# A change to a kernel

A Trainium2 kernel in Tile. Each change is traced through the code before it is run; then its result is given, and at the end why.

## The inputs

From the reference program:

~~~python
D_MODEL = 1024
BATCH = 1
SEQ = 256
DEPTH = 2
MEM_LEN = 256
HEAD_DIM = 64
SELF_WIDTH = 3 * D_MODEL // 4
N_MOBA_HEADS = SELF_WIDTH // HEAD_DIM
N_DIFF_HEADS = SELF_WIDTH // (2 * HEAD_DIM)
N_MEM_HEADS = 4
MEM_WIDTH = N_MEM_HEADS * HEAD_DIM
A_IN = 3 * SELF_WIDTH + MEM_WIDTH
B_IN = SELF_WIDTH + MEM_WIDTH
D_FF = 4 * D_MODEL
MOBA_BLOCK = 256
MOBA_TOPK = 3
Q_BLOCK = 128
MOBA_Q_CHUNK = 32
ROPE_THETA = 10000.0
EPS = 1e-6
NEG = -1e30
N_A_LAYERS = DEPTH // 2
N_B_LAYERS = DEPTH - N_A_LAYERS
N_HEADS = 16
HEAD_DIM_2 = D_MODEL // N_HEADS
D_FF_2 = ((8 * D_MODEL // 3 + 127) // 128) * 128
CONV_WIDTH = 3
CHUNK = 64
N_A_LAYERS_2 = DEPTH // 2
N_B_LAYERS_2 = DEPTH - N_A_LAYERS_2
RMS_EPS = 1e-6
FORGET_BIAS = 3.0
_drawn_inputs = setup_inputs
def setup_inputs(seed=0):
    out = dict(first_inputs(seed))
    for name, value in second_inputs(seed + 1).items():
        if name != "x":
            out[name + "_2"] = value
    return out
def setup_inputs(seed=0):
    import zlib
    import numpy as np
    out = dict(_drawn_inputs(seed))
    spreads = {}
    factors = {'a_lambda': 4.633,
     'a_subln': 2.685,
     'a_mem_norm': 8.0,
     'kv_norm': 6.894,
     'b_norm_attn': 8.0,
     'b_mem_norm': 8.0,
     'b_norm_mlp': 3.401,
     'fox_pre_g_2': 2.785}
    for name, (base, spread) in spreads.items():
        noise = np.random.default_rng([zlib.crc32(name.encode()), seed]).standard_normal(out[name].shape)
        drawn = base * np.exp(spread * noise) if base else spread * noise
        out[name] = __import__('jax').numpy.asarray(drawn.astype(out[name].dtype))
    for name, factor in factors.items():
        out[name] = (out[name] * factor).astype(out[name].dtype)
    return out
~~~

## The kernel

This version passes the check below.

~~~python
import math
from contextlib import ExitStack
import numpy as np
import concourse.bass as bass
import concourse.tile as tile
from concourse import mybir
F32 = mybir.dt.float32
F32R = mybir.dt.float32r
AF = mybir.ActivationFunctionType
ALU = mybir.AluOpType
PSUM = bass.MemoryType.PSUM
S, D, P = 256, 1024, 128
NT = S // P
KC = D // P
SELF_W = 768
F1 = 4 * D
F2 = ((8 * D // 3 + 127) // 128) * 128
H2 = 16
NEG = -1e30
EPS = 1e-6
LAM_INIT = 0.8 - 0.6 * math.exp(-0.3 * 0)
C_ID = 0
C_COS = C_ID + P
C_SIN = C_COS + 128
C_MASK = C_SIN + 128
C_STRICT = C_MASK + 256
C_TRI = C_STRICT + 256
C_ONE = C_TRI + P
C_N = C_ONE + 256
def const_table():
    c = np.zeros((P, C_N), np.float32)
    i = np.arange(P)
    c[:, C_ID:C_ID + P] = np.eye(P)
    half = 32
    inv = (1.0 / (np.float32(10000.0) ** (np.arange(half, dtype=np.float32) / half))).astype(np.float32)
    ang = np.arange(S, dtype=np.float32)[:, None] * inv[None, :]
    cos, sin = np.cos(ang).astype(np.float32), np.sin(ang).astype(np.float32)
    for t in range(NT):
        cc, ss = cos[t * P:(t + 1) * P], sin[t * P:(t + 1) * P]
        ct, st = np.concatenate([cc, cc], 1), np.concatenate([-ss, ss], 1)
        o = t * 64
        c[:, C_COS + o:C_COS + o + 64] = ct
        c[:, C_SIN + o:C_SIN + o + 64] = st
    c[:, C_MASK + P:C_MASK + 2 * P] = np.where(i[None, :] <= i[:, None], 0.0, NEG)
    c[:, C_STRICT + P:C_STRICT + 2 * P] = np.where(i[None, :] < i[:, None], 0.0, NEG)
    c[:, C_TRI:C_TRI + P] = np.where(i[:, None] <= i[None, :], 1.0, 0.0)
    c[:, C_ONE:C_ONE + 256] = 1.0
    return c
def body(ctx, tc, d, out):
    nc = tc.nc
    mm = nc.tensor.matmul
    act = nc.scalar.activation
    V = nc.vector
    cst = ctx.enter_context(tc.tile_pool(name="cst", bufs=1))
    wp = ctx.enter_context(tc.tile_pool(name="wp", bufs=1))
    ap_ = ctx.enter_context(tc.tile_pool(name="act", bufs=1))
    sm = ctx.enter_context(tc.tile_pool(name="sm", bufs=4))
    pp = ctx.enter_context(tc.tile_pool(name="pp", bufs=1, space=PSUM))
    O_BUFS = 2
    W_BUFS, RAW_BUFS, A_BUFS, T_BUFS, E_BUFS = 8, 3, 6, 3, 5
    nc.scalar.preload_act_table_set("natural_log_exp_and_others")
    def t512(name):
        return ap_.tile([P, 512], F32, name=name, tag="ev", bufs=E_BUFS)
    def a512(name, tag="at"):
        return ap_.tile([P, 512], F32, name=name, tag=tag, bufs=A_BUFS if tag == "at" else T_BUFS)
    def o256():
        return ap_.tile([P, 256], F32, name="on", tag="on", bufs=O_BUFS)
    def acc_tile(i=0):
        tag = ("acc", "pt", "po")[i]
        return pp.tile([P, 512], F32, name="acc", tag=tag, bufs=1 if i else 2)
    def tp_tile(tag="ht"):
        return pp.tile([P, 4, P], F32, name="tp", tag=tag, bufs=2 if tag == "ht" else 1)
    def sc_tile():
        return pp.tile([P, 512], F32, name="sc", tag="sc", bufs=2)
    def bc_row(ap1d, n):
        return bass.AP(tensor=ap1d.tensor, offset=ap1d.offset, ap=[[0, P], [1, n]])
    def gbc(ap1d):
        g = ap_.tile([P, D], F32, name="gb", tag="gb", bufs=1)
        with tc.issue_after(pows[3].ins):
            nc.gpsimd.dma_start(g, bc_row(ap1d, D))
        return g
    mem = ap_.tile([P, NT, D], F32, name="mem", tag="vt", bufs=1)
    x = cst.tile([P, NT, D], F32, name="x")
    con = cst.tile([P, C_N], F32, name="con")
    gr0, gr1 = t512("gr0"), t512("gr1")
    early = ["b_mem_norm", "a_norm_attn"]
    late = ["a_norm_mlp", "kv_norm", "b_norm_attn", "b_norm_mlp", "sb_pre_g_2", "kv_norm_g_2", "fox_pre_g_2",
            ("ffn_pre_g_2", 0), ("ffn_pre_g_2", 1)]
    def vec(n):
        if isinstance(n, tuple):
            return d[n[0]][n[1]]
        a = d[n]
        return a if len(a.shape) == 1 else a[0]
    def load_rows(dst, src, t):
        for c in range(2):
            cs = slice(c * 512, (c + 1) * 512)
            nc.sync.dma_start(dst[:, t, cs], src[0, t * P:(t + 1) * P, cs])
    load_rows(mem, d["mem"], 0)
    nc.scalar.dma_start(con[:, :P], d["con"][:, :P])
    nc.gpsimd.dma_start(gr0[:KC, :P], vec("a_mem_norm").rearrange("(c p) -> c p", p=P))
    ident = con[:, C_ID:C_ID + P]
    junk = cst.tile([P, 512], mybir.dt.bfloat16, name="junk")
    mhalf = cst.tile([P, 8], F32, name="mhalf")
    V.memset(mhalf, -0.5)
    gain = {}
    def to_columns(rows, n, dst):
        tp = tp_tile()
        nc.tensor.transpose(tp[:, 0, :n], rows[:n, :P], ident[:n, :n])
        V.tensor_copy(dst, tp[:, 0, :n])
    def gain_columns(rows, names, tag):
        g = cst.tile([P, len(names) * KC], F32, name=tag)
        to_columns(rows, len(names) * KC, g)
        for i, n in enumerate(names):
            gain[n] = g[:, i * KC:(i + 1) * KC]
    def load(kcs, segs):
        n = sum(s[2] for s in segs)
        r = wp.tile([P, 2048], F32, name="raw", tag="raw", bufs=RAW_BUFS)
        rv = r[:, :len(kcs) * n].rearrange("p (k n) -> p k n", n=n)
        o = 0
        for w, c0, m, _ in segs:
            wv = w.rearrange("(k p) n -> p k n", p=P)
            nc.sync.dma_start(rv[:, :, o:o + m], wv[:, kcs[0]:kcs[-1] + 1, c0:c0 + m])
            o += m
        return rv
    def split(rv, kcs, segs):
        K, n = rv.shape[1], rv.shape[2]
        per = 1 if n > 512 else 2
        res = []
        for k0 in range(0, K, per):
            k1 = min(K, k0 + per)
            hi = wp.tile([P, 1024], F32R, name="whi", tag="whi", bufs=W_BUFS)
            lo = wp.tile([P, 1024], F32R, name="wlo", tag="wlo", bufs=W_BUFS)
            hv = hi[:, :(k1 - k0) * n].rearrange("p (k n) -> p k n", n=n)
            lv = lo[:, :(k1 - k0) * n].rearrange("p (k n) -> p k n", n=n)
            if segs[0][3] is None:
                act(hv, rv[:, k0:k1], AF.Copy)
                V.tensor_tensor(lv, rv[:, k0:k1], hv.bitcast(F32), op=ALU.subtract)
            else:
                for k in range(k0, k1):
                    o = 0
                    for i, (_, _, m, g) in enumerate(segs):
                        if i + 1 < len(segs) and segs[i + 1][3] is g:
                            continue
                        e = sum(s[2] for s in segs[:i + 1])
                        gk = g[:, kcs[k]:kcs[k] + 1]
                        act(hv[:, k - k0, o:e], rv[:, k, o:e], AF.Copy, scale=gk)
                        V.scalar_tensor_tensor(lv[:, k - k0, o:e], rv[:, k, o:e], gk,
                                               hv[:, k - k0, o:e].bitcast(F32), op0=ALU.mult, op1=ALU.subtract)
                        o = e
            for k in range(k0, k1):
                res.append((hv[:, k - k0], lv[:, k - k0]))
        return res
    def weights(segs, between=None, after=()):
        pieces = [(0, 4), (4, 8)] if between is None else [(0, 2), (2, 4), (4, 8)]
        raw = []
        for a, b in pieces:
            kcs = list(range(a, b))
            raw.append((load(kcs, segs), kcs, segs))
            if between is not None and a == 0:
                between()
        with ExitStack() as order:
            for i in after:
                order.enter_context(tc.issue_after(i.ins))
            return [h for r in raw for h in split(*r)]
    def rows(w, k):
        segs = [(w, 0, D, None)]
        return split(load([k, k + 1], segs), [k, k + 1], segs)
    def mm3(acc, a, b, start, stop):
        mm(acc, lhsT=a[0], rhs=b[0], start=start, stop=False)
        mm(acc, lhsT=a[0], rhs=b[1], start=False, stop=False)
        mm(acc, lhsT=a[1], rhs=b[0], start=False, stop=stop)
    pows = []
    def power(ms, n):
        r = sm.tile([P, n], F32, name="rstd", bufs=6)
        pows.append(nc.gpsimd.tensor_tensor(r, ms, mhalf[:, :n], op=ALU.pow))
        return r
    def rstd_of(ss, n, width, scale):
        ms = sm.tile([P, n], F32, name="ms")
        q = scale ** -2
        V.tensor_scalar(ms, ss, q / width, q * EPS, op0=ALU.mult, op1=ALU.add)
        return power(ms, n)
    def row_rstd(lo, hi):
        ss = sm.tile([P, 2], F32, name="ss")
        for c, src in enumerate((lo, hi)):
            act(junk, src, AF.Square, accum_out=ss[:, c:c + 1])
        m0 = sm.tile([P, 1], F32, name="m0")
        V.tensor_scalar(m0, ss[:, 0:1], 1.0 / D, EPS, op0=ALU.mult, op1=ALU.add)
        ms = sm.tile([P, 1], F32, name="ms1")
        V.scalar_tensor_tensor(ms, ss[:, 1:2], 1.0 / D, m0, op0=ALU.mult, op1=ALU.add)
        return power(ms, 1)
    def x_rstd(t, src=None):
        src = x if src is None else src
        return row_rstd(src[:, t, :512], src[:, t, 512:])
    def yT_tiles():
        y = ap_.tile([P, KC, 2, S], F32R, name="yT", tag="yT", bufs=2)
        return y[:, :, 0], y[:, :, 1], y
    def to_T(dst, t, y, c0, g=None):
        n = y.shape[1] // P
        tp = tp_tile()
        for i in range(n):
            nc.tensor.transpose(tp[:, i, :], y[:, i * P:(i + 1) * P], ident)
        ts = slice(t * P, (t + 1) * P)
        if g is None:
            h, l = dst[0][:, c0:c0 + n, ts], dst[1][:, c0:c0 + n, ts]
            last = (act(h, tp[:, :n], AF.Copy),
                    V.tensor_tensor(l, tp[:, :n], h.bitcast(F32), op=ALU.subtract))
        else:
            for i in range(n):
                h, l = dst[0][:, c0 + i, ts], dst[1][:, c0 + i, ts]
                gk = g[:, c0 + i:c0 + i + 1]
                last = (act(h, tp[:, i], AF.Copy, scale=gk),
                        V.scalar_tensor_tensor(l, tp[:, i], gk, h.bitcast(F32), op0=ALU.mult, op1=ALU.subtract))
        return last
    def row_T(dst, t, xt, g=None, scale=None):
        for c in range(2):
            y = xt[:, c * 512:(c + 1) * 512]
            if scale is not None:
                ys = t512("y")
                V.tensor_scalar(ys, y, scale, None, op0=ALU.mult)
                y = ys
            last = to_T(dst, t, y, 4 * c, g)
        return last
    def tslice(yT, k, t):
        return (yT[0][:, k, t * P:(t + 1) * P], yT[1][:, k, t * P:(t + 1) * P])
    def mm_rows(acc, yT, t, ws):
        for k in range(KC):
            h = tslice(yT, k, t)[0]
            mm(acc, lhsT=h, rhs=ws[k][0], start=k == 0, stop=False)
            mm(acc, lhsT=h, rhs=ws[k][1], start=False, stop=False)
        for k in range(KC):
            mm(acc, lhsT=tslice(yT, k, t)[1], rhs=ws[k][0], start=False, stop=k == KC - 1)
    def proj(yT, segs, evac, ws=None):
        projs(yT, [(segs, evac)], None if ws is None else [ws])
    def projs(yT, parts, ws=None, after=()):
        if ws is None:
            ws = [weights(segs, after=after if i else ()) for i, (segs, _) in enumerate(parts)]
        for t in range(NT):
            for (segs, evac), w in zip(parts, ws):
                acc = acc_tile()[:, :sum(s[2] for s in segs)]
                mm_rows(acc, yT, t, w)
                evac(t, acc)
    def columns_T(acc, yT, ws, o):
        for k in range(KC):
            mm3(acc, tuple(h[:, o:o + P] for h in ws[k]), (yT[0][:, k, :], yT[1][:, k, :]), k == 0, k == KC - 1)
    def along_rows(rs):
        tp = tp_tile()
        for t in range(NT):
            nc.tensor.transpose(tp[:, t, :], rs[t].to_broadcast([P, P]), ident)
        R = cst.tile([P, S], F32, name="R", tag="R")
        V.tensor_copy(R, tp[:, :NT])
        return R
    def eighth(r):
        r8 = sm.tile([P, 1], F32, name="r8")
        V.tensor_scalar(r8, r, 0.125, None, op0=ALU.mult)
        return r8
    def rope(acc, t, r, dst):
        n = acc.shape[1]
        h = n // 64
        a = acc.rearrange("p (h s e) -> p h s e", s=2, e=32)
        cb, sb = C_COS + t * 64, C_SIN + t * 64
        cos = con[:, cb:cb + 64][:, None, :].to_broadcast([P, h, 64])
        t1, t2 = t512("rp1")[:, :n], t512("rp2")[:, :n]
        t2v = t2.rearrange("p (h s e) -> p h s e", s=2, e=32)
        V.scalar_tensor_tensor(t1.rearrange("p (h e) -> p h e", e=64), acc.rearrange("p (h e) -> p h e", e=64), r,
                               cos, op0=ALU.mult, op1=ALU.mult)
        for s in range(2):
            sn = con[:, sb + 32 * s:sb + 32 * s + 32][:, None, :].to_broadcast([P, h, 32])
            V.scalar_tensor_tensor(t2v[:, :, s], a[:, :, 1 - s], r, sn, op0=ALU.mult, op1=ALU.mult)
        V.tensor_tensor(dst, t1, t2, op=ALU.add)
    def heads_T(z, dst, t, p0):
        n = z.shape[1] // P
        tp = tp_tile()
        for i in range(n):
            nc.tensor.transpose(tp[:, i, :], z[:, i * P:(i + 1) * P], ident)
        act(dst[p0 // 4][:, p0 % 4:p0 % 4 + n, t * P:(t + 1) * P], tp[:, :n], AF.Copy)
    def scores(qs, ks, t, nk):
        n = len(qs[0])
        svs = [pairs(sc_tile(), nk, n) for _ in qs]
        for i in range(n):
            for sv, q, k in zip(svs, qs, ks):
                mm(sv[:, i], lhsT=q[i][:, t * P:(t + 1) * P], rhs=k[i][:, :nk], start=True, stop=True)
        return svs
    def row_scores(qT, kT, pr, t, nk, n=2):
        def heads(x):
            return [[x[pr // 4][c * 64:(c + 1) * 64, pr % 4 + j] for j in range(n)] for c in range(2)]
        return scores(heads(qT), heads(kT), t, nk)
    def pairs(tile_, nk, n=2):
        return tile_[:, :n * nk].rearrange("p (c k) -> p c k", c=n)
    def softmax_p(sv, causal, nk):
        n = sv.shape[1]
        p = pairs(a512("e"), nk, n)
        sums = sm.tile([P, n], F32, name="sums")
        nm = sm.tile([P, n], F32, name="nm")
        if causal:
            m = con[:, C_MASK + 256 - nk:C_MASK + 256]
            src = p
            for c in range(n):
                V.tensor_tensor_reduce(out=src[:, c], in0=sv[:, c], in1=m, scale=1.0, scalar=-3.0e38,
                                       op0=ALU.add, op1=ALU.max, accum_out=nm[:, c:c + 1])
        else:
            V.tensor_reduce(out=nm, in_=sv, op=ALU.max, axis=mybir.AxisListType.X)
            src = sv
        nn = sm.tile([P, n], F32, name="nn")
        V.tensor_scalar(nn, nm, -1.0, None, op0=ALU.mult)
        for c in range(n):
            act(p[:, c], src[:, c], AF.Exp, bias=nn[:, c:c + 1], accum_out=sums[:, c:c + 1])
        r = sm.tile([P, n], F32, name="rs")
        V.reciprocal(r, sums)
        return p, r
    def blocks_T(blocks):
        n = len(blocks)
        tp = tp_tile("pt")
        for i, b in enumerate(blocks):
            nc.tensor.transpose(tp[:, i, :], b, ident)
        pT = a512("pT", "pT")[:, :n * P].rearrange("p (n k) -> p n k", k=P)
        act(pT, tp[:, :n], AF.Copy)
        return pT
    def soft(sv, causal, nk):
        p, r = softmax_p(sv, causal, nk)
        for c in range(sv.shape[1]):
            V.tensor_scalar(p[:, c], p[:, c], r[:, c:c + 1], None, op0=ALU.mult)
        return p
    def weights_T(p, nk):
        return blocks_T([p[:, c, b * P:(b + 1) * P] for c in range(p.shape[1]) for b in range(nk // P)])
    def out_T(oT, t, o, c0):
        n = o.shape[1]
        h, l = (oT[i][:, c0:c0 + n, t * P:(t + 1) * P] for i in range(2))
        act(h, o, AF.Copy)
        V.tensor_tensor(l, o, h.bitcast(F32), op=ALU.subtract)
    def stick(sv, causal, nk):
        n = sv.shape[1]
        a, b = pairs(a512("ka"), nk, n), pairs(a512("kb"), nk, n)
        m = con[:, C_STRICT + 256 - nk:C_STRICT + 256][:, None, :].to_broadcast([P, n, nk])
        one = con[:, C_ONE:C_ONE + nk]
        V.tensor_tensor(a, sv, m, op=ALU.add)
        act(b, a, AF.Abs)
        act(b, b, AF.Exp, scale=-1.0)
        act(b, b, AF.Ln, bias=1.0)
        V.scalar_tensor_tensor(b, a, 0.0, b, op0=ALU.max, op1=ALU.add)
        for c in range(n):
            V.tensor_tensor_scan(out=b[:, c, ::-1], data0=one, data1=b[:, c, ::-1], initial=0.0,
                                 op0=ALU.mult, op1=ALU.add)
        V.tensor_tensor(a, a, b, op=ALU.subtract)
        act(a, a, AF.Exp)
        return a
    def quad(qT, kT, vcol, pr, t, causal, oT, c0, weigh=soft, n=2):
        nk = (t + 1) * P if causal else S
        nb = nk // P
        pTs = [weights_T(weigh(sv, causal, nk), nk) for sv in row_scores(qT, kT, pr, t, nk, n)]
        o = tp_tile("ht")
        for j in range(n):
            for b in range(nb):
                for c in range(2):
                    mm(o[c * 64:(c + 1) * 64, j], lhsT=vcol(b, 2 * (pr + j) + c), rhs=pTs[c][:, j * nb + b],
                       start=b == 0, stop=b == nb - 1)
        out_T(oT, t, o[:, :n], c0)
    def qk_tiles():
        return ([ap_.tile([P, 4, S], F32, name="qT", tag=f"q{i}", bufs=1) for i in range(2)],
                [ap_.tile([P, 4, S], F32, name="kT", tag=f"k{i}", bufs=1) for i in range(2)],
                ap_.tile([P, NT, D], F32, name="vt", tag="vt", bufs=1))
    def copy_to(dst, acc, scale):
        act(dst, acc, AF.Copy, scale=scale)
    class OutProj:
        def __init__(self, oT, w, order):
            self.oT, self.w, self.order, self.ws = oT, w, order, {}
        def run(self, t):
            a = [acc_tile(c + 1 if t else 0) for c in range(2)]
            todo = [(k, c) for k in self.order[:4] for c in range(2)] + [(k, c) for c in range(2) for k in self.order[4:]]
            for k, c in todo:
                if k not in self.ws:
                    k2 = k // 2 * 2
                    self.ws[k2], self.ws[k2 + 1] = rows(self.w, k2)
                b = tuple(h[:, c * 512:(c + 1) * 512] for h in self.ws[k])
                mm3(a[c], tslice(self.oT, k, t), b, k == self.order[0], k == self.order[-1])
            return a
    def add_residual(t, a, scale=None):
        for c in range(2):
            xs = x[:, t, c * 512:(c + 1) * 512]
            if scale is None:
                V.tensor_tensor(xs, a[c], xs, op=ALU.add)
            else:
                V.scalar_tensor_tensor(xs, a[c], scale, xs, op0=ALU.mult, op1=ALU.add)
    def add_post(t, a, g, then=None):
        r = row_rstd(a[0], a[1])
        ys = []
        for c in range(2):
            y = t512("py")
            V.tensor_tensor(y, a[c], g[:, c * 512:(c + 1) * 512], op=ALU.mult)
            ys.append(y)
        for c in range(2):
            xs = x[:, t, c * 512:(c + 1) * 512]
            V.scalar_tensor_tensor(xs, ys[c], r, xs, op0=ALU.mult, op1=ALU.add)
            if then is not None:
                then(t, c)
    n_u, last_gelu = [0], []
    def u_split(u):
        n_u[0] += 1
        hl = ap_.tile([P, 2, 512], F32R, name="u", tag=("q0", "q1", "k0", "k1")[n_u[0] % 4], bufs=1)
        hi, lo = hl[:, 0], hl[:, 1]
        act(hi, u, AF.Copy)
        V.tensor_tensor(lo, u, hi.bitcast(F32), op=ALU.subtract)
        return hi, lo
    def up_pair(yT, ws, o, j):
        s = t512("s")
        for i in range(2):
            b = sc_tile() if j == 0 else pp.tile([P, 512], F32, name="up", tag="ht", bufs=2)
            cs = slice(o + i * P, o + (i + 1) * P)
            for k in range(KC):
                mm(b, lhsT=ws[k][0][:, cs], rhs=yT[2][:, k].rearrange("p a s -> p (a s)"), start=k == 0, stop=False)
            for k in range(KC):
                mm(b[:, :S], lhsT=ws[k][1][:, cs], rhs=yT[0][:, k], start=False, stop=k == KC - 1)
            si = s[:, i * S:(i + 1) * S]
            act(si, b[:, S:], AF.Copy)
            V.tensor_tensor(si, b[:, :S], si, op=ALU.add)
        return s
    def up_tokens(yT, ws, f):
        pair = [None, None]
        for t in range(NT):
            acc = acc_tile()
            mm_rows(acc, yT, t, ws)
            ut = t512("ut")
            act(ut, acc, f)
            tp = tp_tile()
            for i in range(4):
                nc.tensor.transpose(tp[:, i, :], ut[:, i * P:(i + 1) * P], ident)
            for j in range(2):
                if t == 0:
                    pair[j] = t512("ur")
                pv = pair[j].rearrange("p (i s) -> p i s", s=S)
                act(pv[:, :, t * P:(t + 1) * P], tp[:, 2 * j:2 * j + 2], AF.Copy)
        return pair
    class Down:
        def __init__(self, w, n, finish, keep=3):
            self.w, self.n, self.finish, self.keep = w, n, finish, keep
            self.pend, self.accs = [], None
        def put(self, u, j):
            self.pend.append((u, j))
            if len(self.pend) > 1 and self.pend[0][1] < self.n - self.keep:
                self.go([self.pend.pop(0)])
        def go(self, items, last=False):
            if self.accs is None:
                self.accs = [[acc_tile(c + 1 if t else 0) for c in range(2)] for t in range(NT)]
            ws = [rows(self.w, 2 * j) for _, j in items]
            for t in range(NT):
                todo = [(u, j, wd, i, c) for (u, j), wd in zip(items, ws) for i in range(2) for c in range(2)]
                if last and t:
                    todo.sort(key=lambda e: e[4])
                for u, j, wd, i, c in todo:
                    o = i * S + t * P
                    a = (u[0][:, o:o + P], u[1][:, o:o + P])
                    b = tuple(h[:, c * 512:(c + 1) * 512] for h in wd[i])
                    mm3(self.accs[t][c], a, b, j == 0 and i == 0, j == self.n - 1 and i == 1)
                if last:
                    self.finish(t, self.accs[t])
        def end(self):
            self.go(self.pend, last=True)
    def mlp(yT, w_up, w_down, finish):
        dn = Down(w_down, F1 // 256, finish)
        for g in range(F1 // 512):
            ws = weights([(w_up, g * 512, 512, None)])
            rs = up_tokens(yT, ws, AF.Copy) if g == 0 else [None, None]
            for j in range(2):
                r = up_pair(yT, ws, j * 256, j) if rs[j] is None else rs[j]
                u = t512("u")
                V.scalar_tensor_tensor(u, r, 0.0, r, op0=ALU.max, op1=ALU.mult)
                dn.put(u_split(u), g * 2 + j)
        dn.end()
    def conv_ffn(yT, w_up, cw, cb, w_down, finish, chain):
        nch = F2 // P
        dn = Down(w_down, nch // 2, finish)
        for g in range(nch // 2):
            ws = weights([(w_up, g * 256, 256, None), (w_up, F2 + g * 256, 256, None)],
                         after=chain if g == 1 else ())
            hs = up_tokens(yT, ws, AF.Copy) if g == 0 else [None, None]
            cs = []
            for j in range(2):
                s = hs[j]
                if s is None:
                    s = up_pair(yT, ws, j * 256, j)
                h = t512("cv")
                for i in range(2):
                    ch = j * nch + 2 * g + i
                    hi, pi = h[:, i * S:(i + 1) * S], s[:, i * S:(i + 1) * S]
                    act(hi, pi, AF.Identity, scale=cw(2, ch), bias=cb(ch))
                    for tap, sh in ((1, 1), (0, 2)):
                        V.scalar_tensor_tensor(hi[:, sh:], pi[:, :S - sh], cw(tap, ch), hi[:, sh:],
                                               op0=ALU.mult, op1=ALU.add)
                cs.append(h)
            u = cs[0]
            last_gelu[:] = [act(u, u, AF.Gelu_apprx_tanh)]
            V.tensor_tensor(u, u, cs[1], op=ALU.mult)
            dn.put(u_split(u), g)
        dn.end()
    mkT, mv = {}, {}
    mT = yT_tiles()
    row_T(mT, 0, mem[:, 0])
    gain_columns(gr0, ["a_mem_norm"], "g_first")
    mr = []
    def kv_segs(l):
        return [(d[l + "_w_mem_kv"][0], 0, 512, gain[l + "_mem_norm"])]
    def mem_kv(l, ws=None):
        mkT[l] = [cst.tile([P, 2, S], F32, name="mkT" + l)]
        mv[l] = cst.tile([P, NT, 256], F32, name="mv" + l)
        def ev(t, acc):
            mk = t512("mk")
            copy_to(mk[:, :256], acc[:, :256], mr[t])
            copy_to(mv[l][:, t], acc[:, 256:], mr[t])
            heads_T(mk[:, :256], mkT[l], t, 0)
        proj(mT, kv_segs(l), ev, ws)
    def mem_attend(l, qmT, t, oT):
        quad(qmT, mkT[l], lambda b, h: mv[l][:, b, h * 64:(h + 1) * 64], 0, t, False, oT, 6)
    ws = weights(kv_segs("a"), lambda: load_rows(mem, d["mem"], 1))
    for i, n in enumerate(early):
        nc.sync.dma_start(gr1[i * KC:(i + 1) * KC, :P], vec(n).rearrange("(c p) -> c p", p=P))
    row_T(mT, 1, mem[:, 1])
    gain_columns(gr1, early, "g_early")
    mr += [x_rstd(t, mem) for t in range(NT)]
    mem_kv("a", ws)
    ws = weights(kv_segs("b"))
    for t in range(NT):
        load_rows(x, d["x"], t)
    nc.sync.dma_start(con[:, P:], d["con"][:, P:])
    xT = yT_tiles()
    for t in range(NT):
        row_T(xT, t, x[:, t], gain["a_norm_attn"])
    xr = [x_rstd(t) for t in range(NT)]
    mem_kv("b", ws)
    nch2 = 2 * F2 // P
    conv = [cst.tile([P, 4 * nch2], F32, name=f"conv{l}") for l in range(2)]
    small = ap_.tile([P, D], F32, name="small", tag="gb", bufs=1)
    gr2, lp = small[:, :P], small[:, P:P + 256]
    cr = small[:, 384:896].rearrange("p (l h e) -> p l h e", l=2, h=2)
    gsub = cst.tile([P, P], F32, name="gsub")
    with tc.issue_after(pows[-1].ins):
        nc.gpsimd.dma_start(lp, bc_row(d["a_lambda"], 256))
        nc.gpsimd.dma_start(gsub, bc_row(d["a_subln"], P))
        for i, n in enumerate(late):
            nc.gpsimd.dma_start(gr2[i * KC:(i + 1) * KC, :], vec(n).rearrange("(c p) -> c p", p=P))
        for l in range(2):
            for k in range(4):
                src = d["conv_w_2"][l, k] if k < 3 else d["conv_b_2"][l]
                nc.gpsimd.dma_start(cr[k % 2 * nch2:(k % 2 + 1) * nch2, l, k // 2],
                                    src.rearrange("(c p) -> c p", p=P))
    def tables():
        gain_columns(gr2, late, "g_late")
        for l in range(2):
            for h in range(2):
                to_columns(cr[:, l, h], 2 * nch2, conv[l][:, 2 * h * nch2:2 * (h + 1) * nch2])
    def layer_a(yT, rs):
        w = d["a_w_in"][0]
        qT, kT, v = qk_tiles()
        qmT = [cst.tile([P, 2, S], F32, name="qmT", tag="qmT")]
        oT = yT_tiles()
        r8 = [eighth(r) for r in rs]
        def turned(q):
            def f(t, acc):
                z = t512("z")
                rope(acc, t, r8[t] if q else rs[t], z)
                heads_T(z, qT if q else kT, t, 0)
            proj(yT, [(w, 0 if q else SELF_W, 512, None)], f)
        def qk_rest(t, acc):
            for q, dst, o in ((True, qT, 0), (False, kT, 256)):
                z = t512("z")[:, :256]
                rope(acc[:, o:o + 256], t, r8[t] if q else rs[t], z)
                heads_T(z, dst, t, 4)
        def v_first(t, acc):
            copy_to(v[:, t, 0:512], acc, rs[t])
        def v_qm(t, acc):
            copy_to(v[:, t, 512:768], acc[:, :256], rs[t])
            z = t512("z")[:, :256]
            V.tensor_scalar(z, acc[:, 256:], rs[t], 0.125, op0=ALU.mult, op1=ALU.mult)
            heads_T(z, qmT, t, 0)
        def diff(h, t, n=2):
            nk = (t + 1) * P
            nb = t + 1
            pr = [softmax_p(sv, True, nk) for sv in row_scores(qT, kT, h, t, nk, n)]
            nl = sm.tile([P, n], F32, name="nl")
            V.tensor_scalar(nl, pr[1][1], nlam, None, op0=ALU.mult)
            on = o256() if n == 2 else t512("on")
            wt = pr[0][0]
            for j in range(n):
                V.tensor_scalar(pr[1][0][:, j], pr[1][0][:, j], nl[:, j:j + 1], None, op0=ALU.mult)
                V.scalar_tensor_tensor(wt[:, j], pr[0][0][:, j], pr[0][1][:, j:j + 1], pr[1][0][:, j],
                                       op0=ALU.mult, op1=ALU.add)
            wT = blocks_T([wt[:, j, b * P:(b + 1) * P] for j in range(n) for b in range(nb)])
            o = tp_tile("po")
            for j in range(n):
                for b in range(nb):
                    mm(o[:, j], lhsT=wT[:, j * nb + b], rhs=v[:, b, (h + j) * P:(h + j + 1) * P],
                       start=b == 0, stop=b == nb - 1)
            ss = sm.tile([P, n], F32, name="ssd")
            for j in range(n):
                act(junk[:, :P], o[:, j], AF.Square, accum_out=ss[:, j:j + 1])
            rr = rstd_of(ss, n, P, 1.0 - LAM_INIT)
            for j in range(n):
                V.scalar_tensor_tensor(on[:, j * P:(j + 1) * P], o[:, j], rr[:, j:j + 1], gsub,
                                       op0=ALU.mult, op1=ALU.mult)
            to_T(oT, t, on, h)
        turned(False)
        turned(True)
        lpv = lp.rearrange("p (a e) -> p a e", e=64)
        lq = t512("lq")[:, :128].rearrange("p (a e) -> p a e", e=64)
        V.tensor_tensor(lq, lpv[:, 0:4:2], lpv[:, 1:4:2], op=ALU.mult)
        ls = sm.tile([P, 2], F32, name="ls")
        V.tensor_reduce(out=ls, in_=lq, op=ALU.add, axis=mybir.AxisListType.X)
        act(ls, ls, AF.Exp)
        nlam = cst.tile([P, 1], F32, name="nlam")
        V.scalar_tensor_tensor(nlam, ls[:, 1:2], -LAM_INIT, ls[:, 0:1], op0=ALU.add, op1=ALU.subtract)
        proj(yT, [(w, 2 * SELF_W, 512, None)], v_first)
        diff(0, 0, 4)
        proj(yT, [(w, 2 * SELF_W + 512, 256, None), (w, 3 * SELF_W, 256, None)], v_qm)
        diff(0, 1)
        tables()
        mem_attend("a", qmT, 0, oT)
        proj(yT, [(w, 4 * P, 256, None), (w, SELF_W + 4 * P, 256, None)], qk_rest)
        diff(2, 1)
        diff(4, 0)
        mem_attend("a", qmT, 1, oT)
        diff(4, 1)
        return OutProj(oT, d["a_w_out"][0], [0, 1, 2, 3, 6, 7, 4, 5])
    def layer_b(yT, rs, first):
        wkv, wq = d["w_kv"], d["b_w_in"][0]
        gk, gq = gain["kv_norm"], gain["b_norm_attn"]
        qT, kT, v = qk_tiles()
        qmT = [cst.tile([P, 2, S], F32, name="qmT", tag="qmT")]
        oT = yT_tiles()
        r8 = [eighth(r) for r in rs]
        def turned(q):
            def f(t, acc):
                z = t512("z")
                rope(acc, t, r8[t] if q else rs[t], z)
                heads_T(z, qT if q else kT, t, 0)
            proj(yT, [(wq, 0, 512, gq) if q else (wkv, 0, 512, gk)], f)
        def v_first(t, acc):
            copy_to(v[:, t, 0:512], acc, rs[t])
        def k_v(t, acc):
            copy_to(v[:, t, 512:768], acc[:, 256:], rs[t])
            z = t512("z")[:, :256]
            rope(acc[:, :256], t, rs[t], z)
            heads_T(z, kT, t, 4)
        def q_qm(t, acc):
            z = t512("z")
            rope(acc[:, :256], t, r8[t], z[:, :256])
            heads_T(z[:, :256], qT, t, 4)
            V.tensor_scalar(z[:, 256:], acc[:, 256:], rs[t], 0.125, op0=ALU.mult, op1=ALU.mult)
            heads_T(z[:, 256:], qmT, t, 0)
        def at(pr, t, n=2):
            quad(qT, kT, lambda b, h: v[:, b, h * 64:(h + 1) * 64], pr, t, True, oT, pr, n=n)
        turned(False)
        turned(True)
        proj(yT, [(wkv, SELF_W, 512, gk)], v_first)
        at(0, 0, 4)
        proj(yT, [(wq, 512, 256, gq), (wq, SELF_W, 256, gq)], q_qm)
        at(0, 1)
        mem_attend("b", qmT, 0, oT)
        proj(yT, [(wkv, 512, 256, gk), (wkv, SELF_W + 512, 256, gk)], k_v)
        at(2, 1)
        at(4, 0)
        mem_attend("b", qmT, 1, oT)
        at(4, 1)
        return OutProj(oT, d["b_w_out"][0], [0, 1, 2, 3, 6, 7, 4, 5])
    def layer_sb(yT, rs, first):
        w = d["sb_w_qkv_2"][0]
        qT, kT, v = qk_tiles()
        oT = yT_tiles()
        def qk(pr):
            ws = weights([(w, pr * P, 256, None), (w, D + pr * P, 256, None)])
            for i in range(2):
                acc = acc_tile()
                for j in range(2):
                    columns_T(acc[:, j * S:(j + 1) * S], yT, ws, (2 * j + i) * P)
                dst = (pr + i) // 4, (pr + i) % 4
                V.scalar_tensor_tensor(qT[dst[0]][:, dst[1]], acc[:, :S], 0.125, R, op0=ALU.mult, op1=ALU.mult)
                V.tensor_tensor(kT[dst[0]][:, dst[1]], acc[:, S:], R, op=ALU.mult)
        def vv(c):
            return ([(w, 2 * D + c * 512, 512, None)],
                    lambda t, acc: copy_to(v[:, t, c * 512:(c + 1) * 512], acc, rs[t]))
        def at(pr, t, n=2):
            quad(qT, kT, lambda b, h: v[:, b, h * 64:(h + 1) * 64], pr, t, True, oT, pr, stick, n)
        projs(yT, [vv(0), vv(1)], after=first)
        R = along_rows(rs)
        qk(0)
        qk(2)
        at(0, 0, 4)
        at(0, 1)
        qk(4)
        at(2, 1)
        qk(6)
        at(4, 0, 4)
        at(4, 1)
        at(6, 1)
        return OutProj(oT, d["sb_w_o_2"][0], list(range(KC)))
    def layer_fox(yT, rs, first):
        wkv, wq = d["w_kvf_2"], d["fox_w_q_2"][0]
        gk, gq = gain["kv_norm_g_2"], gain["fox_pre_g_2"]
        v = ap_.tile([P, NT, D], F32, name="vt", tag="vt", bufs=1)
        oT = yT_tiles()
        sums = tc.dram_tile([H2, 3, S], F32, name="sums")
        lf = cst.tile([P, NT, H2], F32, name="lf")
        bf = cst.tile([P, H2], F32, name="bf")
        with tc.issue_after(pows[3].ins):
            nc.gpsimd.dma_start(bf, bc_row(d["b_f_2"], H2))
        with tc.issue_after(last_gelu[0].ins):
            nc.scalar.preload_act_table_set("natural_log_exp_and_others")
        tri = con[:, C_TRI:C_TRI + P]
        one = con[:, C_ONE:C_ONE + P]
        lu = cst.tile([P, NT, H2], F32, name="lu")
        def v_f(t, acc):
            copy_to(v[:, t, D - 320:], acc[:, :320], rs[t])
            V.scalar_tensor_tensor(lu[:, t], acc[:, 320:], rs[t], bf, op0=ALU.mult, op1=ALU.add)
            if t == 0:
                return
            a = sm.tile([P, NT, H2], F32, name="fa", bufs=1)
            act(a, lu, AF.Abs)
            act(a, a, AF.Exp, scale=-1.0)
            act(a, a, AF.Ln, bias=1.0)
            V.scalar_tensor_tensor(lf, lu, 0.0, a, op0=ALU.min, op1=ALU.subtract)
            f = tp_tile()
            mm(f[:H2, 0], lhsT=lf[:, 0], rhs=tri, start=True, stop=True)
            mm(f[:H2, 1], lhsT=lf[:, 0], rhs=one, start=True, stop=False)
            mm(f[:H2, 1], lhsT=lf[:, 1], rhs=tri, start=False, stop=True)
            fr = ap_.tile([P, 4, S], F32, name="fr", tag="gb", bufs=1)
            act(fr[:H2, 0], f[:H2, :2], AF.Copy)
            act(fr[:H2, 2], f[:H2, :2], AF.Copy, scale=-1.0)
            V.memset(fr[:H2, 1], 1.0)
            nc.gpsimd.dma_start(sums, fr[:H2, :3])
        def vv(c0, n):
            return [(wkv, D + c0, n, gk)], lambda t, acc: copy_to(v[:, t, c0:c0 + n], acc, rs[t])
        aug = {}
        def qk(g):
            for q in (True, False):
                tag = "q" if q else "k"
                aug[g, q] = ap_.tile([P, 4, S], F32, name="aug", tag=tag + str(g % 2), bufs=1)
                row = 0 if q else 1
                nc.gpsimd.dma_start(aug[g, q][64:66], sums[g * 4:(g + 1) * 4, row:row + 2].rearrange("h r s -> r h s"))
            ws = weights([(wkv, g * 256, 256, gk), (wq, g * 256, 256, gq)])
            for i in range(2):
                acc = acc_tile()
                for j in range(2):
                    columns_T(acc[:, j * S:(j + 1) * S], yT, ws, (2 * j + i) * P)
                for c in range(2):
                    r = slice(c * 64, (c + 1) * 64)
                    V.tensor_tensor(aug[g, False][:64, 2 * i + c], acc[r, :S], R[r], op=ALU.mult)
                    V.scalar_tensor_tensor(aug[g, True][:64, 2 * i + c], acc[r, S:], 0.125, R[r],
                                           op0=ALU.mult, op1=ALU.mult)
        def at(g, t):
            nk = (t + 1) * P
            nb = t + 1
            o = tp_tile("ht")
            n = 2 if t else 4
            for h0 in range(0, 4, n):
                sv, = scores([[aug[g, True][:66, h0 + c] for c in range(n)]],
                             [[aug[g, False][:66, h0 + c] for c in range(n)]], t, nk)
                pT = weights_T(soft(sv, True, nk), nk)
                for j in range(0, n, 2):
                    for b in range(nb):
                        for c in range(2):
                            h = 4 * g + h0 + j + c
                            mm(o[c * 64:(c + 1) * 64, (h0 + j) // 2], lhsT=v[:, b, h * 64:(h + 1) * 64],
                               rhs=pT[:, (j + c) * nb + b], start=b == 0, stop=b == nb - 1)
            out_T(oT, t, o[:, :2], 2 * g)
        projs(yT, [([(wkv, 2 * D - 320, 320 + H2, gk)], v_f)])
        R = along_rows(rs)
        projs(yT, [vv(0, 384)])
        qk(0)
        qk(1)
        at(0, 0)
        at(0, 1)
        projs(yT, [vv(384, 320)])
        at(1, 0)
        qk(2)
        at(2, 0)
        at(1, 1)
        qk(3)
        at(3, 0)
        at(2, 1)
        at(3, 1)
        return OutProj(oT, d["fox_w_o_2"][0], list(range(KC)))
    def before_mlp(op, g):
        yT, r2 = yT_tiles(), []
        for t in range(NT):
            add_residual(t, op.run(t))
            row_T(yT, t, x[:, t], g)
            r = x_rstd(t)
            s = sm.tile([P, 1], F32, name="r2", bufs=4)
            V.tensor_tensor(s, r, r, op=ALU.mult)
            r2.append(s)
        return yT, r2
    def run_mlp(l, op):
        yT, r2 = before_mlp(op, gain[l + "_norm_mlp"])
        nxt = {}
        def finish(t, a):
            if t == 0:
                nxt["yT"], nxt["r"] = yT_tiles(), []
            add_residual(t, a, r2[t])
            if l == "b":
                if t == 0:
                    nxt["g"] = gbc(d["final_norm"])
                r = x_rstd(t)
                V.scalar_tensor_tensor(x[:, t], x[:, t], r, nxt["g"], op0=ALU.mult, op1=ALU.mult)
            last = row_T(nxt["yT"], t, x[:, t], gain["sb_pre_g_2"] if l == "b" else None)
            nxt.setdefault("last", last)
            nxt["r"].append(x_rstd(t))
        mlp(yT, d[l + "_w_up"][0], d[l + "_w_down"][0], finish)
        return nxt["yT"], nxt["r"], nxt["last"]
    def run_ffn(l, op, g_post):
        yT = yT_tiles()
        g = gbc(g_post)
        for t in range(NT):
            add_post(t, op.run(t), g)
            last = row_T(yT, t, x[:, t], gain["ffn_pre_g_2", l], x_rstd(t))
        g2 = gbc(d["ffn_post_g_2"][l])
        nxt = {}
        def store(t, c):
            nc.sync.dma_start(out[0, t * P:(t + 1) * P, c * 512:(c + 1) * 512], x[:, t, c * 512:(c + 1) * 512])
        def finish(t, a):
            add_post(t, a, g2, store if l else None)
            if l == 0:
                if t == 0:
                    nxt["yT"], nxt["r"] = yT_tiles(), []
                last = row_T(nxt["yT"], t, x[:, t])
                nxt.setdefault("last", last)
                nxt["r"].append(x_rstd(t))
        nn = 2 * F2 // P
        ct = conv[l]
        conv_ffn(yT, d["w_up_2"][l], lambda tap, ch: ct[:, tap * nn + ch:tap * nn + ch + 1],
                 lambda ch: ct[:, 3 * nn + ch:3 * nn + ch + 1], d["w_down_2"][l], finish, last)
        return nxt.get("yT"), nxt.get("r"), nxt.get("last")
    st = run_mlp("a", layer_a(xT, xr))
    st = run_mlp("b", layer_b(*st))
    st = run_ffn(0, layer_sb(*st), d["sb_post_g_2"][0])
    run_ffn(1, layer_fox(*st), d["fox_post_g_2"][0])
_INS = ["x", "mem", "a_norm_attn", "a_w_in", "a_lambda", "a_subln", "a_mem_norm", "a_w_mem_kv", "a_w_out",
        "a_norm_mlp", "a_w_up", "a_w_down", "kv_norm", "w_kv", "b_norm_attn", "b_w_in", "b_mem_norm",
        "b_w_mem_kv", "b_w_out", "b_norm_mlp", "b_w_up", "b_w_down", "final_norm", "sb_pre_g_2", "sb_w_qkv_2",
        "sb_w_o_2", "sb_post_g_2", "kv_norm_g_2", "w_kvf_2", "b_f_2", "fox_pre_g_2", "fox_w_q_2", "fox_w_o_2",
        "fox_post_g_2", "ffn_pre_g_2", "w_up_2", "conv_w_2", "conv_b_2", "w_down_2", "ffn_post_g_2"]
def kernel(**inputs):
    import concourse.bacc as bacc
    from concourse.bass_utils import run_bass_kernel_spmd
    nc = bacc.Bacc("TRN2", target_bir_lowering=False, num_devices=1)
    arrays, d = {}, {}
    for name in _INS:
        a = np.ascontiguousarray(inputs[name])
        arrays["in_" + name] = a
        d[name] = nc.dram_tensor("in_" + name, a.shape, mybir.dt.from_np(a.dtype), kind="ExternalInput").ap()
    con = const_table()
    arrays["in_con"] = con
    d["con"] = nc.dram_tensor("in_con", con.shape, F32, kind="ExternalInput").ap()
    out = nc.dram_tensor("out_h", (1, S, D), F32, kind="ExternalOutput").ap()
    with tile.TileContext(nc) as tc:
        with ExitStack() as ctx:
            body(ctx, tc, d, out)
    r = run_bass_kernel_spmd(nc, [arrays], core_ids=[0])
    return r.results[0]["out_h"]
~~~

## The check

Each version is built for the chip and then run in the instruction-level simulator with its race detector on. The run must end, and the outputs must be finite and agree with the reference within bounds. A version can fail by a data race, a semaphore race, a deadlock, NaN or inf, wrong values, a read of memory that it has not written, or a refusal by the build. The simulator fills memory that was never written with NaN and refuses most reads of bytes that still belong to an earlier tile. Tile gives a tile its slot at its first write; tiles of one tag take their slots in the order in which the code first writes them, while other ready work may be reordered; a deadlock over slots is found when the kernel is built. The race detector takes semaphore waits and drains, with what follows from them, as order. Queue order serves between TensorE's matmuls and transposes, except in the row-tile case below; on another engine it does not order a compute instruction's write after an earlier compute instruction's read, whatever the distance. It also counts as data races, when nothing orders them, two engines on one PSUM bank and 32-partition quadrant, reads included; two matmuls from different row tiles of one tiling mode into one bank and quadrant; and two Pool instructions in which different Q7 cores both read or both write the same 16 partitions, the cores being counted from each operand's start partition. A wait on an engine's compute instruction covers its earlier compute instructions. Most reads of SBUF or PSUM bytes last written under another tensor's name are refused, padding included.

## Change 1, to the kernel above

~~~diff
--- before.py
+++ after.py
@@ -249,6 +249,11 @@
         R = cst.tile([P, S], F32, name="R", tag="R")
         V.tensor_copy(R, tp[:, :NT])
         return R
+    def together(calls):
+        first = calls[0]()
+        with tc.issue_after(first.ins), tc.high_priority():
+            for c in calls[1:]:
+                c()
     def eighth(r):
         r8 = sm.tile([P, 1], F32, name="r8")
         V.tensor_scalar(r8, r, 0.125, None, op0=ALU.mult)
@@ -270,15 +275,14 @@
     def heads_T(z, dst, t, p0):
         n = z.shape[1] // P
         tp = tp_tile()
-        for i in range(n):
-            nc.tensor.transpose(tp[:, i, :], z[:, i * P:(i + 1) * P], ident)
+        together([lambda i=i: nc.tensor.transpose(tp[:, i, :], z[:, i * P:(i + 1) * P], ident) for i in range(n)])
         act(dst[p0 // 4][:, p0 % 4:p0 % 4 + n, t * P:(t + 1) * P], tp[:, :n], AF.Copy)
     def scores(qs, ks, t, nk):
         n = len(qs[0])
         svs = [pairs(sc_tile(), nk, n) for _ in qs]
-        for i in range(n):
-            for sv, q, k in zip(svs, qs, ks):
-                mm(sv[:, i], lhsT=q[i][:, t * P:(t + 1) * P], rhs=k[i][:, :nk], start=True, stop=True)
+        together([lambda sv=sv, q=q[i], k=k[i]: mm(sv[:, i], lhsT=q[:, t * P:(t + 1) * P], rhs=k[:, :nk],
+                                                   start=True, stop=True)
+                  for i in range(n) for sv, q, k in reversed(list(zip(svs, qs, ks)))])
         return svs
     def row_scores(qT, kT, pr, t, nk, n=2):
         def heads(x):
@@ -310,8 +314,8 @@
     def blocks_T(blocks):
         n = len(blocks)
         tp = tp_tile("pt")
-        for i, b in enumerate(blocks):
-            nc.tensor.transpose(tp[:, i, :], b, ident)
+        together([lambda i=i, b=b: nc.tensor.transpose(tp[:, i, :], b, ident)
+                  for i, b in reversed(list(enumerate(blocks)))])
         pT = a512("pT", "pT")[:, :n * P].rearrange("p (n k) -> p n k", k=P)
         act(pT, tp[:, :n], AF.Copy)
         return pT
@@ -348,11 +352,9 @@
         nb = nk // P
         pTs = [weights_T(weigh(sv, causal, nk), nk) for sv in row_scores(qT, kT, pr, t, nk, n)]
         o = tp_tile("ht")
-        for j in range(n):
-            for b in range(nb):
-                for c in range(2):
-                    mm(o[c * 64:(c + 1) * 64, j], lhsT=vcol(b, 2 * (pr + j) + c), rhs=pTs[c][:, j * nb + b],
-                       start=b == 0, stop=b == nb - 1)
+        together([lambda j=j, b=b, c=c: mm(o[c * 64:(c + 1) * 64, j], lhsT=vcol(b, 2 * (pr + j) + c),
+                                           rhs=pTs[c][:, j * nb + b], start=b == 0, stop=b == nb - 1)
+                  for j in range(n) for b in range(nb) for c in (1, 0)])
         out_T(oT, t, o[:, :n], c0)
     def qk_tiles():
         return ([ap_.tile([P, 4, S], F32, name="qT", tag=f"q{i}", bufs=1) for i in range(2)],
~~~

### Trace

1. The hunks, in order.
- `together`: new helper. It runs `calls[0]()`, then the rest under `tc.issue_after(first.ins)` and `tc.high_priority()`. No buffers.
- `heads_T`: transposes into `tp[:, i, :]` (PSUM tag "ht", 2 slots) become lambdas with `i=i`.
- `scores`: matmuls into `sv[:, i]` (PSUM tag "sc", 2 slots) become lambdas with defaults `sv, q, k`. The order of the two tiles is reversed.
- `blocks_T`: transposes into `tp` (tag "pt", 1 slot), in reversed order, with `i=i, b=b`.
- `quad`: matmuls into `o` (tag "ht") with `j, b, c` bound. `c` now runs 1, 0.

2. The helper. `first.ins` needs the builder to return an instruction object. The kernel uses `.ins` on the results of `act` and `gpsimd.tensor_tensor`. The return values of `transpose` and `matmul`, and the definition of `tc.high_priority`, are not printed, so nothing is concluded from them. All calls in each list are TensorE instructions. The added edges lead from the first call to later calls of the same list, in program order, so they form no cycle by themselves.

3. `heads_T`. Is `i` captured per lambda? `lambda i=i:` evaluates the default at creation. For n=4 the writes go to `tp[:, 0..3]`; for n=2 to `tp[:, 0..1]`. The reader `act(..., tp[:, :n], AF.Copy)` sees exactly those blocks. Unchanged in effect.

4. `scores`, the binding. The lambda header is `lambda sv=sv, q=q[i], k=k[i]:`. The defaults are evaluated inside the comprehension, so `q` and `k` are the right head for each `i`. The body holds `mm(sv[:, i], ...)`, and `i` is not among the defaults. Is it read at creation or at call? It is a free variable of the comprehension's loop `for i in range(n)`. The list is built completely before `together` calls anything, so every lambda reads `i = n-1`. `t` and `nk` are arguments of `scores` and do not vary.

5. First call of `scores`: `diff(0, 0, 4)` in `layer_a`. Here nk=128, n=4, and `svs` holds two views `pairs(sc_tile(), 128, 4)` of shape [128, 4, 128], each a full 2 KiB bank. The eight calls are:
- i=0: `svs[1][:, 3]` from q head (c=1, j=0), then `svs[0][:, 3]` from (c=0, j=0);
- i=1 and i=2: the same two destinations, columns 384..511;
- i=3: the same destinations again, with the heads that belong there.

Each has `start=True, stop=True`. The Trainium skill page "PSUM — Partial Sum Buffer" states that such a matmul clears the written bits over its region and overwrites its own output, and that bytes it does not write keep their old data. MATMULs complete in program order, so block 3 ends with the last one issued. Columns 0..383 of both tiles receive no write.

6. Do the repeated writes to `sv[:, 3]` race before any reader? All writes to `svs[0]` take operands from partitions 0..63 (`c * 64:(c + 1) * 64`, c=0), and all writes to `svs[1]` from partitions 64..127. Each bank is therefore written from one row tile only, and queue order serves between those TensorE instructions. The two row tiles target two live tiles of tag "sc", in different banks. No race arises here.

7. Does the reversed order deadlock on "sc" slots? `svs[1]` is now first written before `svs[0]`. The tag has `bufs=2` and one call holds at most two tiles. The previous pair is released by readers in `softmax_p` or `stick`, or in `up_pair`, which do not depend on the new pair. Both tiles get a slot whichever comes first.

8. The reader. `diff` calls `softmax_p(sv, True, nk)` on `svs[0]`, and the causal branch runs
`V.tensor_tensor_reduce(out=src[:, c], in0=sv[:, c], in1=m, ...)` for c = 0..3. At c=0 it reads columns 0..127 of the tile. Who wrote these bytes under this tile's name? By step 5, no instruction. Has an earlier tile used the bank? `sc_tile()` is called only in `scores` and `up_pair`. The first `up_pair` lies in `run_mlp("a", ...)`, after `layer_a`. `mem_kv`, `turned` and `proj` use "acc" and "ht". So `diff(0, 0, 4)` opens the first two "sc" tiles of the kernel, and columns 0..383 have never been written by anything in those slots.

9. How this shows. The bytes do not belong to an earlier "sc" tile, so two outcomes are open in this first call: the read is flagged as a read of unwritten memory, or it delivers the NaN fill. With NaN, `src[:, 0..2]`, the `Exp` output and `wt` become NaN for heads 0..2 and flow into `oT` and `x`.

10. The later calls. After `proj(... v_qm)` comes `diff(0, 1)`: nk=256, n=2, views [128, 2, 256]. All four matmuls write `sv[:, 1]`, columns 256..511. The reader at c=0 takes columns 0..255, still never written. `mem_attend("a", qmT, 0, oT)` has nk=256, n=2 and reads the whole view in `V.tensor_reduce(out=nm, in_=sv, ...)`, with the same hole. `diff(4, 0)` has nk=128, n=2: writes go to columns 128..255, reads to 0..255. `mem_attend("a", qmT, 1, oT)` follows and reads 0..255, of which 128..255 were last written by a `diff(4, 0)` tile. That read of an earlier tile's bytes is refused by the simulator on every schedule, if the run gets that far. The last calls, `at(g, t)` in `layer_fox`, have the same defect with n=4 and n=2.

11. `blocks_T`. Both `i` and `b` are bound, so block `i` lands in `tp[:, i, :]`, for n=4 in order 3, 2, 1, 0. The blocks are disjoint and nothing accumulates, so cleared bits leave the data intact. `act(pT, tp[:, :n], ...)` reads all n written blocks.

12. `quad`. All of `j, b, c` are bound; `nb`, `pr`, `o` and `pTs` are fixed. For nb=2, j=0 the order is (b0,c1) start, (b0,c0) start, (b1,c1), (b1,c0). Does the second start clear the first group's bits? c=1 writes partitions 64..127 (quadrants 2, 3) and c=0 writes 0..63 (quadrants 0, 1). The zero region is per bank and written quadrants, so the groups are independent. The starts of j=1 come after j=0 has stopped in program order. Operands start at partition 0 with K=128, one row tile.

13. Weighing. Hunks 2, 4 and 5 keep their results. The late-bound `i` in `scores` is certain on every schedule: blocks 0..n-2 of each score tile are never written and are read by `softmax_p`. The first meeting is `in0=sv[:, 0]` in `diff(0, 0, 4)`, a read of unwritten PSUM. A stop on NaN at that point is the alternative; failing that, the stale read of step 10 is refused before any output is compared. A build refusal over `high_priority` is possible but not shown by the printed lines. The forecast is a failure by reading memory that was not written.

Verdict before the run: it reads memory that it has not written, or goes out of bounds (chance of passing: 2 in 100).

### Result

The version read memory that it had not written, or went out of bounds.

~~~text
RuntimeError: Attempt to read data for psum tensor sc_713 (id: 29) accessed memory that's uninitialized
~~~

## Trying a fix

Step 4 found the fault: the lambda in `scores` leaves `i` unbound, so all calls write `sv[:, n-1]`. The message's psum tensor `sc_713` is an "sc" tile, likely of `diff(0, 0, 4)`, read at `in0=sv[:, c]`. Binding `i` per lambda fills every block; the other lists already bind their indices.

~~~diff
--- before.py
+++ after.py
@@ -281,6 +281,6 @@
         n = len(qs[0])
         svs = [pairs(sc_tile(), nk, n) for _ in qs]
-        together([lambda sv=sv, q=q[i], k=k[i]: mm(sv[:, i], lhsT=q[:, t * P:(t + 1) * P], rhs=k[:, :nk],
-                                                   start=True, stop=True)
+        together([lambda i=i, sv=sv, q=q[i], k=k[i]: mm(sv[:, i], lhsT=q[:, t * P:(t + 1) * P], rhs=k[:, :nk],
+                                                        start=True, stop=True)
                   for i in range(n) for sv, q, k in reversed(list(zip(svs, qs, ks)))])
         return svs
~~~

With `i=i` each matmul writes its own block, so all n blocks of both "sc" tiles are written before `softmax_p` or `stick` reads them. The helper evidently built, since the run reached the simulator. What the first fault may hide is an ordering problem: priorities moving TensorE work between the row tiles. The two banks are separate and the start flags stay in order, so a pass is likely. Chance of passing: 85 in 100.

The patched version passed the check.

The pass confirms that the unbound `i` was the fault and that no second one stood behind it in the simulator; the patched version was not run on a chip. The patch cures the fault: `i=i` gives each matmul its own block. It adds no order and gives up no part of the change. No other place needs mending. The reordering in `scores`, `blocks_T` and `quad` passed together with it, and no run tested one of them alone.

## Why change 1 failed

The deciding rule comes from the code and the message: a lambda looks up a free loop variable when it is called, and the simulator refuses most reads of bytes that no write has filled. Before the change the loop in `scores` called `mm` at once, with the current `i`. The fault would stand on a chip too (not run): by the page that step 5 names, unwritten bytes keep old data, so softmax would take leftover values as scores.

The trace in hindsight. Step 4 decided it by finding `i` missing from the lambda defaults; steps 5 and 8 followed it to the unwritten columns. Step 13's "Hunks 2, 4 and 5" counts by the five entries of step 1; the diff has four hunks, and its second holds `scores` as well as `heads_T`. The result settles step 9: the read is refused. The run that reached the simulator settles step 2, which left the unprinted builder code open: `first.ins` and `tc.high_priority()` build. The patched version keeps the reorderings of steps 7, 11 and 12, which the check accepts together. The stale read of step 10 comes from the same unbound `i` and is absent from the patched version.

To carry over. When a loop of instruction calls becomes a list of lambdas that run later, check that every loop variable in each body is bound when its lambda is made, for instance as a default, including the index of the output slice. Then confirm that each block the reader takes still has a writer.
